# A change to a kernel

A Trainium2 kernel in Tile for eight cores. Each change is traced through the code before it is run; then its result is given, and at the end why.

## The inputs

From the reference program:

~~~python
D_MODEL = 1024
BATCH = 1
SEQ = 256
DEPTH = 2
N_A_LAYERS = DEPTH // 2
N_B_LAYERS = DEPTH - N_A_LAYERS
D_FF = 2816
A_HEADS = 8
A_KEY_DIM = 128
A_VAL_DIM = D_MODEL // A_HEADS
A_FORGET_DIM = A_HEADS * A_KEY_DIM
A_VAL_WIDTH = A_HEADS * A_VAL_DIM
A_IN_WIDTH = 2 * A_FORGET_DIM + 2 * A_VAL_WIDTH
A_CHUNK = 64
B_WINDOWS = (128, 512, 2048)
B_DILATIONS = (1, 4, 16)
B_GROUPS = 3
B_HEADS = 16
B_HEAD_DIM = D_MODEL // B_HEADS
B_QKV_WIDTH = B_GROUPS * B_HEADS * B_HEAD_DIM
B_BLOCK = 128
NUM_BUCKETS = 32
MAX_DISTANCE = 2048
EPS = 1e-6
kernel_name = 'yoco_hgrn2_dilated_macaron'
_drawn_inputs = setup_float32
def setup_float32(seed: int = 0) -> dict:
    key = jax.random.key(0)
    ks = jax.random.split(key, 16)
    def dense(k, shape, fan_in):
        return jax.random.normal(k, shape, jnp.float32) * fan_in ** -0.5
    def gain(k, shape):
        return 1.0 + 0.1 * jax.random.normal(k, shape, jnp.float32)
    return {
        'x': jax.random.normal(ks[0], (BATCH, SEQ, D_MODEL), jnp.float32),
        'norm_gain': gain(ks[1], (DEPTH, 3, D_MODEL)),
        'ffn_w_in': dense(ks[2], (DEPTH, 2, D_MODEL, 2 * D_FF), D_MODEL),
        'ffn_w_out': dense(ks[3], (DEPTH, 2, D_FF, D_MODEL), D_FF),
        'a_w_in': dense(ks[4], (N_A_LAYERS, D_MODEL, A_IN_WIDTH), D_MODEL),
        'a_lb_logits': 0.5 * jax.random.normal(ks[5], (N_A_LAYERS + 1, A_FORGET_DIM), jnp.float32),
        'a_out_gain': gain(ks[6], (N_A_LAYERS, A_VAL_DIM)),
        'a_w_out': dense(ks[7], (N_A_LAYERS, A_VAL_WIDTH, D_MODEL), A_VAL_WIDTH),
        'kv_norm': gain(ks[8], (D_MODEL,)),
        'w_kv': dense(ks[9], (D_MODEL, 2 * B_QKV_WIDTH), D_MODEL),
        'k_gain': gain(ks[10], (B_GROUPS, B_HEAD_DIM)),
        'b_w_q': dense(ks[11], (N_B_LAYERS, D_MODEL, B_QKV_WIDTH), D_MODEL),
        'b_q_gain': gain(ks[12], (N_B_LAYERS, B_GROUPS, B_HEAD_DIM)),
        'b_w_o': dense(ks[13], (N_B_LAYERS, B_HEADS * B_HEAD_DIM, D_MODEL), B_HEADS * B_HEAD_DIM),
        'rel_bias': 0.5 * jax.random.normal(ks[14], (NUM_BUCKETS, B_GROUPS * B_HEADS), jnp.float32),
    }
def setup_float32(seed=0):
    import zlib
    import numpy as np
    out = dict(_drawn_inputs(seed))
    spreads = {}
    factors = {'kv_norm': 2.856, 'k_gain': 3.849, 'b_q_gain': 4.094}
    for name, (base, spread) in spreads.items():
        noise = np.random.default_rng([zlib.crc32(name.encode()), seed]).standard_normal(out[name].shape)
        drawn = base * np.exp(spread * noise) if base else spread * noise
        out[name] = __import__('jax').numpy.asarray(drawn.astype(out[name].dtype))
    for name, factor in factors.items():
        out[name] = (out[name] * factor).astype(out[name].dtype)
    return out
def setup_inputs():
    return {k: jnp.asarray(v).astype(jnp.bfloat16) for k, v in setup_float32(0).items()}
~~~

## The kernel

This version passes the check below.

~~~python
import math
import numpy as np
import ml_dtypes
import concourse.bass as bass
from concourse import mybir
BF = mybir.dt.bfloat16
HF = mybir.dt.float16
F32 = mybir.dt.float32
U16 = mybir.dt.uint16
AF = mybir.ActivationFunctionType
ALU = mybir.AluOpType
AX = mybir.AxisListType
EPS = 1e-6
NEG = -1.0e30
WIN = (128, 512, 2048)
DIL = (1, 4, 16)
SHARD = ("core_a", "core_b", "hbm")
MT = ((0, 128), (128, 128), (256, 96))
def input_shard_spec():
    return {
        "ffn_w_out": (None, None, SHARD, None),
        "a_w_out": (None, None, SHARD),
        "b_w_o": (None, None, SHARD),
    }
def _bucket(dist):
    dist = np.asarray(dist, np.int32)
    large = 16 + (np.log(np.maximum(dist, 1) / 16) / math.log(2048 / 16) * 16).astype(np.int32)
    large = np.minimum(large, 31)
    return np.where(dist < 16, dist, large).astype(np.int32)
def _consts():
    I = np.eye(128, dtype=np.float32)
    blk = np.arange(128) // 64
    s = np.arange(128)
    same = (s[:, None] // 32) == (s[None, :] // 32)
    tri = (same & (s[None, :] >= s[:, None])).astype(np.float32)
    cm = (s[:, None] // 32 == np.arange(4)[None, :]).astype(np.float32)
    cm = np.repeat(cm[:, :, None], 128, axis=2).reshape(128, 512)
    cols = [I, 0.5 * I, I[::-1], np.ones((128, 128)), np.full((128, 128), 1.0 / 128),
            (blk[:, None] == blk[None, :]) / 64.0, tri, cm]
    main = np.concatenate(cols, axis=1).astype(ml_dtypes.bfloat16)
    j = np.arange(384)
    dist = 255 - j
    oh = np.zeros((32, 384), np.float32)
    ok = dist >= 0
    oh[_bucket(np.clip(dist, 0, 255))[ok], j[ok]] = 1.0
    mask = np.zeros((6, 384), np.float32)
    for g in range(3):
        bad = (dist < 0) | (dist > WIN[g]) | (dist % DIL[g] != 0)
        mask[2 * g:2 * g + 2, bad] = NEG
    small = np.zeros((32, 384 + 768), np.uint16)
    small[:, 0:384] = oh.astype(ml_dtypes.bfloat16).view(np.uint16)
    small[0:6, 384:] = mask.astype(np.float32).view(np.uint16)
    return main, small.view(ml_dtypes.bfloat16)
class _Ev:
    def __init__(self, t=None, eng=None):
        self.t, self.eng = t, eng
    def set(self, o):
        self.t, self.eng = o.t, o.eng
class _Order:
    HOP = 0.2
    SAME = {"DVE": 0.12, "ACT": 0.05}
    def __init__(self, slots):
        self.clk = {e: 0.0 for e in ("PE", "DVE", "ACT", "POOL", "SP")}
        self.free_at = {k: [0.0] * n for k, n in slots.items()}
        self.fibers = []
        self.table = "silu"
        self.bias = [0.0, 0.0]
        self.half = 0
    def add(self, gen, prio=0.0, half=None):
        f = [gen, None, prio, self.half if half is None else half]
        self.fibers.append(f)
        self._step(f, None)
    def _step(self, f, val):
        outer, self.half = self.half, f[3]
        try:
            f[1] = f[0].send(val) if f[1] is not None else next(f[0])
        except StopIteration:
            self.fibers.remove(f)
        self.half = outer
    def free(self, pool, ev):
        self.free_at[pool].append(ev.t + self.HOP)
    def run(self):
        while self.fibers:
            best = None
            for f in self.fibers:
                eng, dur, deps, pool, tab, bulk = (tuple(f[1]) + (None, None, 0.0)[len(f[1]) - 3:])[:6]
                if any(d.t is None for d in deps):
                    continue
                st = self.clk[eng]
                if pool:
                    if not self.free_at[pool]:
                        continue
                    st = max(st, min(self.free_at[pool]))
                for d in deps:
                    st = max(st, d.t + (self.SAME.get(eng, 0.0) if d.eng == eng else self.HOP))
                sw = tab is not None and tab != self.table
                key = st + f[2] + self.bias[f[3]] + (1.0 if sw else 0.0) + bulk
                if best is None or key < best[0] - 1e-9:
                    best = (key, st + (1.3 if sw else 0.0), f, eng, dur, pool, tab)
            assert best is not None, "streams wait for each other"
            _, st, f, eng, dur, pool, tab = best
            if pool:
                self.free_at[pool].remove(min(self.free_at[pool]))
            if tab is not None:
                self.table = tab
            ev = _Ev(st + dur, eng)
            ev.gap = st - self.clk[eng]
            self.clk[eng] = st + dur
            self._step(f, ev)
def kernel(tc, ins, outs):
    nc = tc.nc
    out = outs[0]
    pe, dve, act, pool_e, sp = nc.tensor, nc.vector, nc.scalar, nc.gpsimd, nc.sync
    ET = mybir.EngineType
    c_main, c_small = _consts()
    t_main = nc.inline_tensor(c_main, name="c_main")
    t_small = nc.inline_tensor(c_small, name="c_small")
    bias_dram = nc.dram_tensor("bias_scratch", (6, 384), BF, kind="Internal")
    S = _Order({"mm": 5, "red": 3})
    MM = 0.075
    BULK = 0.06
    URGENT = -0.15
    XLAT = 1.8
    with tc.sbuf_pool(name="big", bufs=1) as P, \
            tc.sbuf_pool(name="wts", bufs=3) as PW, \
            tc.psum_pool(name="mm", bufs=5) as Pmm, \
            tc.psum_pool(name="red", bufs=3) as Pred, \
            tc.manual_schedule(engines={ET.PE, ET.Activation, ET.DVE, ET.Pool, ET.SP}):
        pid = sp.partition_id()
        o352 = sp.snap(pid * 352)
        o128 = sp.snap(pid * 128)
        o2 = sp.snap(pid * 2)
        early = PW.tile([128, 5632], BF, name="wi")
        xt = early[:, 0:2048].rearrange("p (h d) -> p h d", h=2)
        xs = P.tile([128, 2, 128], BF, name="xs")
        cst = P.tile([128, 7 * 128 + 512], BF, name="cst")
        rows = P.tile([6, 128], BF, name="rows")
        rowsb = P.tile([8, 128], BF, name="rowsb")
        rows0 = P.tile([8, 128], BF, name="rows0")
        csm = P.tile([32, 1152], BF, name="csm")
        oh = csm[:, 0:384]
        mrow = csm[0:6, 384:1152].bitcast(F32)
        rel = P.tile([32, 3, 2], BF, name="rel")
        x2 = ins["x"][0]
        ng = ins["norm_gain"]
        act.dma_start(out=cst[:, 0:128], in_=t_main[:, 0:128])
        sp.dma_start(out=xt[:, 0], in_=x2[0:128, :])
        act.dma_start(out=rows0[:, :], in_=ng[0, 0].rearrange("(k p) -> k p", p=128))
        act.dma_start(out=xt[:, 1], in_=x2[128:256, :])
        WI = {}
        WO = {}
        depth = [3]
        chain = []
        def wdma(metered, out, in_):
            i = sp.dma_start(out=out, in_=in_)
            if metered and len(chain) >= depth[0]:
                tc.add_manual_dep(i.ins, chain[-depth[0]].ins.name,
                                  mybir.DependencyInfo(mybir.DependencyClass.Sync, mybir.DependencyReason.DATA),
                                  reason="pace")
            chain.append(i)
        def load_wi(l, j, n, metered=True):
            w = PW.tile([128, 8, 2, 352], BF, name="wi")
            v = ins["ffn_w_in"][l, j].rearrange("(k p) (t f) -> p k t f", p=128, t=2)
            for k in range(0, 8, n):
                for t in range(2 if n > 1 else 1):
                    if n > 1:
                        wdma(metered, w[:, k:k + n, t], v[:, k:k + n, t, bass.ds(o352, 352)])
                    else:
                        wdma(metered, w[:, k], v[:, k, :, bass.ds(o352, 352)])
            WI[l, j] = w
        def load_wo(l, j, metered=True):
            w = PW.tile([128, 3, 1024], BF, name="wo")
            v = ins["ffn_w_out"][l, j]
            wdma(metered, w[:, 0, :], v[0:128])
            wdma(metered, w[:, 1, :], v[128:256])
            wdma(metered, w[0:96, 2, :], v[256:352])
            WO[l, j] = w
        load_wi(0, 0, 1, False)
        act.dma_start(out=cst[:, 128:1408], in_=t_main[:, 128:1408])
        sp.dma_start(out=xs[:], in_=x2.rearrange("(h p) d -> p h d", p=128)[:, :, bass.ds(o128, 128)])
        sp.dma_start(out=rows[:, :], in_=ng.rearrange("a b d -> (a b) d")[:, bass.ds(o128, 128)])
        load_wo(0, 0, False)
        rowl = P.tile([2, 128], BF, name="rowl")
        sp.dma_start(out=rowl[:, :], in_=ins["a_lb_logits"][:, bass.ds(o128, 128)])
        WA = P.tile([128, 8, 4, 128], BF, name="WA", tag="WA")
        va = ins["a_w_in"][0].rearrange("(k p) (t f) -> p k t f", p=128, t=4)
        for k in range(4):
            wdma(True, WA[:, k], va[:, k, :, bass.ds(o128, 128)])
        sp.dma_start(out=rowsb[0:1, :], in_=ins["kv_norm"][bass.ds(o128, 128)].unsqueeze(0))
        for k in range(4, 6):
            wdma(True, WA[:, k], va[:, k, :, bass.ds(o128, 128)])
        sp.dma_start(out=rowsb[1:2, :], in_=ins["a_out_gain"][0].unsqueeze(0))
        sp.dma_start(out=rowsb[2:5, :].rearrange("p (a d) -> p a d", a=2),
                     in_=ins["k_gain"][:, :].unsqueeze(1).to_broadcast([3, 2, 64]))
        for k in range(6, 8):
            wdma(True, WA[:, k], va[:, k, :, bass.ds(o128, 128)])
        sp.dma_start(out=rowsb[5:8, :].rearrange("p (a d) -> p a d", a=2),
                     in_=ins["b_q_gain"][0].unsqueeze(1).to_broadcast([3, 2, 64]))
        WAO = P.tile([128, 8, 128], BF, name="WAO")
        vo = ins["a_w_out"][0].rearrange("(k p) c -> p k c", p=128)
        wdma(True, WAO[:, 0:4], vo[:, 0:4])
        wdma(True, WAO[:, 4:8], vo[:, 4:8])
        sp.dma_start(out=csm[:], in_=t_small[:])
        sp.dma_start(out=rel[:], in_=ins["rel_bias"].rearrange("b (g h) -> b g h", g=3)[:, :, bass.ds(o2, 2)])
        WKV = P.tile([128, 8, 6, 128], BF, name="WKV")
        WQ = P.tile([128, 8, 3, 128], BF, name="WQ", tag="WA")
        WBO = P.tile([128, 8, 128], BF, name="WBO")
        depth[0] = 2
        load_wi(0, 1, 4)
        load_wo(0, 1)
        load_wi(1, 0, 4)
        load_wo(1, 0)
        def late_loads():
            src = bass.AP(tensor=bias_dram, offset=0, ap=[[1, 128], [384, 6], [1, 256]])
            vk = ins["w_kv"].rearrange("(k p) (t f) -> p k t f", p=128, t=6)
            for k in range(8):
                wdma(True, WKV[:, k], vk[:, k, :, bass.ds(o128, 128)])
                if k == 2:
                    sp.dma_start(out=bias_dram[:, :], in_=brow[:])
            vq = ins["b_w_q"][0].rearrange("(k p) (t f) -> p k t f", p=128, t=3)
            for t in range(3):
                for k in range(0, 8, 4):
                    wdma(True, WQ[:, k:k + 4, t], vq[:, k:k + 4, t, bass.ds(o128, 128)])
            sp.dma_start(out=bt[:], in_=src)
            vb = ins["b_w_o"][0].rearrange("(k p) c -> p k c", p=128)
            wdma(True, WBO[:, 0:4], vb[:, 0:4])
            wdma(True, WBO[:, 4:8], vb[:, 4:8])
            load_wi(1, 1, 4)
            load_wo(1, 1)
        ident = cst[:, 0:128]
        ident_half = cst[:, 128:256]
        flip = cst[:, 256:384]
        ones = cst[:, 384:512]
        tri = cst[:, 768:896].bitcast(U16)
        cmask = cst[:, 896:1408].rearrange("p (c e) -> p c e", c=4)
        ones_mean = P.tile([128, 1], F32, name="ones_mean")
        dve.memset(ones_mean[:], 1.0 / (1024.0 * 16.0))
        guard = P.tile([128, 4, 33], F32, name="guard")
        pool_e.memset(guard[:], 1e-36)
        pool_e.memset(guard[:, :, 0:1], 1.0)
        vxs = [P.tile([128, 128, 4], HF, name=f"vx{h}") for h in range(2)]
        for h in range(2):
            pool_e.memset(vxs[h][:], 0.0)
        fpad = [P.tile([128, 4, 33], F32, name=f"fpad{h}") for h in range(2)]
        for h in range(2):
            pool_e.memset(fpad[h][:], 0.0)
        vt = P.tile([128, 2, 3, 2, 128], HF, name="vt")
        pool_e.memset(vt[:], 0.0)
        khat = P.tile([128, 3, 256], HF, name="khat")
        qz = [P.tile([128, 2, 3, 128], HF, name=f"qz{h}") for h in range(2)]
        ptm = [P.tile([128, 128], HF, name=f"ptm{h}") for h in range(2)]
        for h in range(2):
            pool_e.memset(qz[h][:], 0.0)
            pool_e.memset(ptm[h][:], 0.0)
        identf = P.tile([128, 128], F32, name="identf")
        dve.tensor_copy(identf[:], ident)
        pl4 = [P.tile([128, 128, 4], F32, name=f"pl4{h}") for h in range(2)]
        for h in range(2):
            pool_e.memset(pl4[h][:], 0.0)
        mhalf = P.tile([128, 1], F32, name="mhalf")
        pool_e.memset(mhalf[:], -0.5)
        pre0 = P.tile([128, 1], F32, name="pre0")
        def rsq(src, dst):
            pool_e.tensor_tensor(dst, src, mhalf[:], ALU.pow)
        def addeps(src):
            pool_e.tensor_scalar(src, src, EPS, None, ALU.add)
        POW = 0.52
        cols = P.tile([128, 6], F32, name="cols")
        colsb = P.tile([128, 8], F32, name="colsb")
        coll = P.tile([128, 2], F32, name="coll")
        cols0 = P.tile([128, 8], F32, name="cols0")
        def gcol(i):
            return cols[:, i:i + 1] if i < 6 else colsb[:, i - 6:i - 5]
        lbp = P.tile([128, 4], F32, name="lbp")
        lbn = P.tile([128, 1], F32, name="lbn")
        qk_gain = P.tile([128, 3], F32, name="qk_gain")
        bt = P.tile([128, 6, 256], BF, name="bt")
        brow = P.tile([6, 384], BF, name="brow")
        ev_cols = _Ev()
        ev_bt = _Ev()
        ev_c0 = _Ev()
        ev_colsb = _Ev()
        ev_lb = _Ev()
        ev_exp = _Ev()
        NS = 40
        recv_tiles = []
        def rt(shape, dt, name):
            t = P.tile(shape, dt, name=name)
            recv_tiles.append(t)
            return t
        RA = {}
        for h in range(2):
            for st in range(4):
                RA["a2a", st, h] = RA["a2a", st - 2, h] if st > 1 else rt([128, 8, 128], HF, f"ra2a{st}{h}")
            for st in range(2):
                RA["o", st, h] = rt([128, 8, 128], HF, f"ro{st}{h}")
            for st in range(5):
                RA["x", st, h] = rt([128, 8, 128], HF, f"rx{st}{h}")
                RA["ss", st, h] = rt([128, 128], F32, f"rss{st}{h}")
            RA["kv", h] = rt([128, 8, 128], HF, f"rkv{h}")
            RA["fin", h] = rt([128, 8, 128], BF, f"rfin{h}")
        with tc.collective(replica_groups=[list(range(8))], shared_outs=[t[:] for t in recv_tiles],
                           sems=NS) as cc:
            sems = iter(cc.sems)
            def bcast(dst, src, **kw):
                s = next(sems)
                inc = cc.remote_dma_broadcast_einops(dst, src, remote_sem=s, **kw)
                cc.wait_inc(s, inc, acquire=[dst])
            def W(name, h, shape, dt, bufs=1):
                return P.tile(shape, dt, name=f"{name}{h}", bufs=bufs)
            class H:
                pass
            HS = [H(), H()]
            E_khat = [_Ev(), _Ev()]
            E_vt = [_Ev(), _Ev()]
            zstate = {}
            E_z = [_Ev(), _Ev()]
            def warm(ps, e):
                for _ in range(min(6, int((e.gap - 0.3) / 0.45))):
                    pe.matmul(ps, ident, cst[:, 256:256 + ps.shape[1]], start=True, stop=True)
            def setup():
                e = yield ("PE", 0.1, [_Ev(11.5, "SP")], "red")
                ptr = Pred.tile([128, 6], BF, name="red")
                pe.transpose(ptr[:], rows[:], ident[0:6, 0:6])
                e = yield ("DVE", 0.1, [e])
                dve.tensor_copy(cols[:], ptr[:])
                S.free("red", e)
                ev_cols.set(e)
                e = yield ("PE", 0.1, [_Ev(13.0, "SP")], "red")
                ptr = Pred.tile([128, 2], BF, name="red")
                pe.transpose(ptr[:], rowl[:], ident[0:2, 0:2])
                e = yield ("DVE", 0.2, [e])
                dve.tensor_copy(coll[:], ptr[:])
                S.free("red", e)
                dve.tensor_sub(lbp[:, 0:1], coll[:, 0:1], coll[:, 1:2])
                e = yield ("ACT", 0.2, [e])
                act.activation(lbp[:, 1:2], lbp[:, 0:1], AF.Tanh, scale=0.5)
                e = yield ("DVE", 0.4, [e])
                dve.tensor_scalar(lbp[:, 2:3], lbp[:, 1:2], -0.25, 0.25, ALU.mult, ALU.add)
                dve.tensor_scalar(lbp[:, 3:4], lbp[:, 2:3], -1.0, 1.0, ALU.mult, ALU.add)
                dve.tensor_scalar(lbn[:], lbp[:, 2:3], -1.0, None, ALU.mult)
                ev_lb.set(e)
                S.add(bias(), 0.8)
            def bias():
                e = yield ("PE", 0.1, [_Ev(25.0, "SP")], "red")
                ptr = Pred.tile([128, 8], BF, name="red")
                pe.transpose(ptr[:], rowsb[:], ident[0:8, 0:8])
                e = yield ("DVE", 0.25, [e])
                dve.tensor_copy(colsb[:], ptr[:])
                S.free("red", e)
                dve.scalar_tensor_tensor(qk_gain[:], colsb[:, 2:5], 0.125, colsb[:, 5:8], ALU.mult, ALU.mult)
                ev_colsb.set(e)
                e = yield ("PE", 0.2, [_Ev(32.0, "SP")], "mm")
                pb = Pmm.tile([6, 384], F32, name="mm")
                pe.matmul(pb[:], rel[:].rearrange("b g h -> b (g h)"), oh, start=True, stop=True)
                e = yield ("DVE", 0.45, [e])
                dve.tensor_add(brow[:], pb[:], mrow)
                S.free("mm", e)
                e = yield ("SP", 0.5, [e])
                late_loads()
                ev_bt.set(_Ev(60.0, "DVE"))
            def preload(e, table, fn):
                e = yield ("ACT", 0.1, [e], None, table)
                if table == "exp":
                    ev_exp.set(e)
                t = P.tile([128, 1], F32, name=f"pre{table}")
                if table == "exp":
                    act.preload_act_table_set("natural_log_exp_and_others")
                else:
                    act.activation(t[:], mhalf[:], fn)
            def start(h):
                o = HS[h]
                ex = _Ev((2.4, 3.2)[h], "SP")
                o.er = _Ev()
                o.erg = _Ev()
                S.add(rstart(h, ex), -0.2 if h == 0 else 0.3)
                ecst = _Ev(3.0, "SP")
                if h == 0:
                    e = yield ("PE", 0.1, [ecst], "red")
                    ptr = Pred.tile([128, 8], BF, name="red")
                    pe.transpose(ptr[:], rows0[:], ident[0:8, 0:8])
                    e = yield ("DVE", 0.1, [e])
                    dve.tensor_copy(cols0[:], ptr[:])
                    S.free("red", e)
                    ev_c0.set(e)
                ec0 = ev_c0
                x0 = P.tile([128, 8, 128], HF, name=f"x0{h}")
                exs = []
                for b in range(2):
                    e = yield ("PE", 0.43, [ex, ecst], "mm")
                    pt = Pmm.tile([128, 4, 128], BF, name="mm")
                    for k in range(4):
                        pe.transpose(pt[:, k], xt[:, h, (4 * b + k) * 128:(4 * b + k + 1) * 128], ident)
                    if b and h:
                        ea = yield ("ACT", 1.0, [e, ec0])
                        for k in range(4):
                            act.activation(x0[:, 4 + k], pt[:, k], AF.Copy, scale=cols0[:, 4 + k:5 + k])
                    else:
                        ea = yield ("DVE", 0.6, [e, ec0])
                        dve.tensor_mul(x0[:, 4 * b:4 * b + 4], pt[:], cols0[:, 4 * b:4 * b + 4].unsqueeze(2).to_broadcast([128, 4, 128]))
                    S.free("mm", ea)
                    exs.append(ea)
                o.x, o.ex = x0, exs[1] if exs[1].t > exs[0].t else exs[0]
            def rstart(h, ex):
                e = yield ("ACT", 1.0, [ex])
                junk = early[:, 2048 + 1024 * h:3072 + 1024 * h]
                ss0 = P.tile([128, 1], F32, name=f"ss0{h}")
                act.activation(junk, xt[:, h], AF.Square, scale=1.0 / 32, accum_out=ss0[:])
                e = yield ("POOL", POW, [e])
                rcs = W("rcss", h, [128, 1], F32)
                addeps(ss0[:])
                rsq(ss0[:], rcs[:])
                e_rc = _Ev(e.t, e.eng)
                e_rc.rcs = rcs
                yield from rbcast(h, e_rc)
            def rbcast(h, e_rc):
                o = HS[h]
                e = yield ("PE", 0.43, [e_rc], "red")
                pr3 = Pred.tile([128, 512], F32, name="red")
                warm(pr3[:], e)
                pr3 = pr3[:, 0:128]
                pe.matmul(pr3, e_rc.rcs[:].to_broadcast([128, 128]), identf[:], start=True, stop=True)
                e = yield ("ACT", 0.16, [e])
                rb = W("rb", h, [128, 128], F32)
                act.copy(rb[:], pr3)
                S.free("red", e)
                o.rb = rb
                o.er.set(e)
            def rchain(h, st, ess, e_rc):
                o = HS[h]
                e = yield ("PE", 0.1, [ess], "red")
                pr2 = Pred.tile([128, 1], F32, name="red")
                pe.matmul(pr2[:], RA["ss", st, h][:], ones_mean[:], start=True, stop=True)
                e = yield ("DVE", 0.07, [e])
                a = W(f"ra{st}", h, [128, 1], F32)
                dve.tensor_scalar(a[:], pr2[:], EPS, None, ALU.add)
                S.free("red", e)
                e_rc.a = a
                e_rc.ea.set(e)
                e = yield ("POOL", POW, [e])
                rcs = W(f"rcs{st}", h, [128, 1], F32)
                rsq(a[:], rcs[:])
                e_rc.rcs = rcs
                e_rc.set(e)
                yield from rbcast(h, e_rc)
            def residual(h):
                o = HS[h]
                exs = _Ev(11.0, "SP")
                e = yield ("PE", 0.1, [exs], "red")
                pt = Pred.tile([128, 128], BF, name="red")
                pe.transpose(pt[:], xs[:, h], ident)
                e = yield ("DVE", 0.2, [e])
                r0 = P.tile([128, 128], F32, name=f"res{h}", bufs=2)
                dve.tensor_copy(r0[:], pt[:])
                S.free("red", e)
                o.resid = r0
                yield from regain(h, 1, e, o.erg)
            def regain(h, gi, e, ev):
                o = HS[h]
                e = yield ("DVE", 0.14, [e, ev_cols])
                rg = W("rg", h, [128, 128], F32)
                dve.tensor_scalar(rg[:], o.resid[:], gcol(gi), None, ALU.mult)
                o.rg = rg
                ev.set(e)
            def post(pr, e, h, st, gi, gnext, kv=False):
                o = HS[h]
                e1 = yield ("DVE", 0.46, [e, o.erg], None, None, URGENT)
                pay = W("pay", h, [128, 128], HF)
                dve.scalar_tensor_tensor(pay[:], pr, gcol(gi), o.rg[:], ALU.mult, ALU.add)
                xnew = P.tile([128, 128], F32, name=f"res{h}", bufs=2)
                dve.tensor_add(xnew[:], pr, o.resid[:])
                S.free("red", e1)
                o.resid = xnew
                eb = yield ("POOL", 0.06, [_Ev(e1.t - 0.2, "DVE")])
                dst = RA["x", st, h]
                bcast(dst[:], pay[:], repeat="R p f -> S p R f")
                o.x, o.ex = dst, _Ev(eb.t + XLAT, "DMA")
                o.er = _Ev()
                e = yield ("DVE", 0.2, [e1], None, None, URGENT)
                sq = W("sq", h, [128, 128], HF)
                dve.tensor_mul(sq[:], xnew[:], xnew[:])
                e2 = yield ("PE", 0.06, [e], "red", None, URGENT)
                pssw = Pred.tile([128, 512], F32, name="red")
                warm(pssw[:], e2)
                pss = pssw[:, 0:128]
                pe.matmul(pss, ones, sq[:], start=True, stop=True)
                e = yield ("ACT", 0.16, [e2], None, None, URGENT)
                srow = W("srow", h, [16, 128], F32)
                act.copy(srow[:], pss[0:16])
                S.free("red", e)
                eb = yield ("POOL", 0.06, [e])
                bcast(RA["ss", st, h][:], srow[:], repeat="R p f -> S (R p) f")
                o.e_rc = _Ev()
                o.e_rc.ea = _Ev()
                S.add(rchain(h, st, _Ev(eb.t + XLAT - 0.3, "DMA"), o.e_rc), -0.4)
                if kv:
                    e = yield ("DVE", 0.2, [e1])
                    pay2 = W("pay2", h, [128, 128], HF)
                    dve.tensor_scalar(pay2[:], xnew[:], gcol(6), None, ALU.mult)
                    eb = yield ("POOL", 0.06, [e])
                    bcast(RA["kv", h][:], pay2[:], repeat="R p f -> S p R f")
                    S.add(kvproj(h, _Ev(eb.t + XLAT, "DMA"), o.e_rc), 0.0)
                if gnext is not None:
                    o.erg = _Ev()
                    S.add(regain(h, gnext, e1, o.erg), 0.3)
            def ffn(l, j, h, st, gi, gnext, kv=False, last=False):
                o = HS[h]
                wi, wo = WI[l, j], WO[l, j]
                x, ex, er = o.x, o.ex, o.er
                first = (l, j) == (0, 0)
                hb = W("hb", h, [128, 3, 128], HF)
                ehb = [_Ev(), _Ev(), _Ev()]
                def glu(m, pg, e):
                    M = MT[m][1]
                    e1 = yield ("DVE", 0.2, [e, er])
                    gr = W("gr", h, [128, 128], F32, 2)
                    dve.tensor_mul(gr[0:M], pg[0:M, 0], o.rb[0:M])
                    e2 = yield ("ACT", 0.2, [e1], None, "silu")
                    sg = W("sg", h, [128, 128], HF, 2)
                    act.activation(sg[0:M], gr[0:M], AF.Silu)
                    if m == 2 and (l, j, h) == (1, 0, 1):
                        S.add(preload(e2, "exp", AF.Exp))
                    e3 = yield ("DVE", 0.2, [e1])
                    ur = W("ur", h, [128, 128], HF, 2)
                    dve.tensor_mul(ur[0:M], pg[0:M, 1], o.rb[0:M])
                    S.free("mm", e3)
                    e4 = yield ("DVE", 0.14, [e2, e3])
                    dve.tensor_mul(hb[0:M, m], ur[0:M], sg[0:M])
                    ehb[m].set(e4)
                if first and h == 0:
                    pgs = []
                    for m, (c0, M) in enumerate(MT):
                        yield ("PE", 0.0, [ex], "mm")
                        pgs.append(Pmm.tile([128, 2, 128], F32, name="mm"))
                    for k in range(8):
                        e = yield ("PE", 6 * MM, [ex, _Ev(4.2 + 0.55 * k, "DMA")])
                        for m, (c0, M) in enumerate(MT):
                            for t in range(2):
                                pe.matmul(pgs[m][0:M, t], wi[:, k, t, c0:c0 + M], x[:, k],
                                          start=(k == 0 and t == 0), stop=k == 7, skip_group_check=True)
                    for m in range(3):
                        S.add(glu(m, pgs[m], e))
                else:
                    for m, (c0, M) in enumerate(MT):
                        e = yield ("PE", 8 * MM, [ex, _Ev(8.6 if first else 0.0, "DMA")], "mm", None, BULK)
                        pg = Pmm.tile([128, 2, 128], F32, name="mm")
                        warm(pg[:].rearrange("p a b -> p (a b)"), e)
                        for t in range(2):
                            if t:
                                e = yield ("PE", 8 * MM, [ex], None, None, BULK)
                            for k in range(8):
                                pe.matmul(pg[0:M, t], wi[:, k, t, c0:c0 + M], x[:, k], start=k == 0, stop=k == 7)
                        S.add(glu(m, pg, e))
                pos = []
                for b in range(2):
                    yield ("PE", 0.0, [ehb[0]], "mm")
                    pos.append(Pmm.tile([128, 4, 128], F32, name="mm"))
                eo = [None, None]
                for m, (c0, M) in enumerate(MT):
                    for b in range(2):
                        e = yield ("PE", (0.27 if last else 4 * MM), [ehb[m]], None, None, 0.03)
                        if last:
                            pe.matmul(pos[b][:].rearrange("p a b -> p (a b)"), hb[0:M, m],
                                      wo[0:M, m, b * 512:(b + 1) * 512], start=m == 0, stop=m == 2)
                        else:
                            for s in range(4):
                                c = (4 * b + s) * 128
                                pe.matmul(pos[b][:, s], wo[0:M, m, c:c + 128], hb[0:M, m],
                                          start=(m == 0 and s == 0), stop=m == 2, skip_group_check=True)
                        eo[b] = e
                part = W("part", h, [128, 8, 128], HF)
                ea = yield ("DVE", 0.6, [eo[0]])
                dve.tensor_copy(part[:, 0:4], pos[0][:])
                S.free("mm", ea)
                eb = yield ("ACT", 0.48, [eo[1]])
                act.copy(part[:, 4:8], pos[1][:])
                S.free("mm", eb)
                dst = RA["a2a", sta[l, j], h]
                et = yield ("POOL", 0.06, [ea, eb])
                bcast(dst[:], part[:], rearrange="R P S F -> S P R F")
                if last:
                    e = yield ("PE", 0.2, [], "red")
                    prt = Pred.tile([128, 128], F32, name="red")
                    pe.transpose(prt[:], o.resid[:], identf[:])
                    e = yield ("ACT", 0.2, [e])
                    rT = W("rT", h, [128, 128], F32)
                    act.copy(rT[:], prt[:])
                    S.free("red", e)
                er_ = yield ("PE", 8 * MM, [_Ev(et.t + XLAT, "DMA")], "red")
                prw = Pred.tile([128, 512], F32, name="red")
                warm(prw[:], er_)
                pr = prw[:, 0:128]
                for r in range(8):
                    pe.matmul(pr, ident_half, dst[:, r], start=r == 0, stop=r == 7)
                if not last:
                    yield from post(pr, er_, h, st, gi, gnext, kv=kv)
                    return
                e = yield ("DVE", 0.2, [er_])
                fs = W("fs", h, [128, 128], BF)
                dve.tensor_add(fs[:], pr, rT[:])
                S.free("red", e)
                e = yield ("POOL", 0.06, [e])
                fd = RA["fin", h]
                bcast(fd[:], fs[:], repeat="R p f -> S p R f")
                e = yield ("SP", 0.5, [_Ev(e.t + XLAT, "DMA")])
                sp.dma_start(out=out[0, h * 128:(h + 1) * 128, :].rearrange("p (r f) -> p r f", r=8), in_=fd[:])
            sta = {(0, 0): 0, (0, 1): 1, (1, 0): 2, (1, 1): 3}
            def hgrn(h):
                o = HS[h]
                x, ex, er, e_rc = o.x, o.ex, o.er, o.e_rc
                ef = yield ("PE", 8 * MM, [ex], "mm", None, BULK)
                pm = Pmm.tile([128, 2, 128], F32, name="mm")
                warm(pm[:].rearrange("p a b -> p (a b)"), ef)
                for i, t in enumerate((1, 0)):
                    if i:
                        ef = yield ("PE", 8 * MM, [ex], None, None, BULK)
                    for k in range(8):
                        pe.matmul(pm[:, i], WA[:, k, t], x[:, k], start=k == 0, stop=k == 7)
                ev = yield ("PE", 4 * 0.13, [ex], "mm", None, BULK)
                pv = Pmm.tile([128, 2, 128], F32, name="mm")
                for k in range(8):
                    if k == 4:
                        ev = yield ("PE", 4 * 0.13, [ex], None, None, BULK)
                    pe.matmul(pv[:], x[:, k], WA[:, k, 2:4], start=k == 0, stop=k == 7)
                vb = W("vb", h, [128, 128], HF)
                sg = W("hsg", h, [128, 128], HF)
                e_v, e_vx = _Ev(), _Ev()
                vx = vxs[h]
                def vside():
                    e = yield ("ACT", 0.25, [ev, e_rc])
                    act.activation(vb[:], pv[:, 0], AF.Copy, scale=e_rc.rcs[:])
                    e_v.set(e)
                    e2 = yield ("ACT", 0.25, [ev, e_rc], None, "silu")
                    act.activation(sg[:], pv[:, 1], AF.Silu, scale=e_rc.rcs[:])
                    S.free("mm", e2)
                    for c in range(4):
                        e3 = yield ("POOL", 0.33, [e])
                        cs = slice(32 * c, 32 * c + 32)
                        pool_e.tensor_copy(vx[cs, :, c], vb[cs, :])
                    e_vx.set(e3)
                S.add(vside(), 0.1)
                e = yield ("DVE", 0.2, [ef, er])
                fr = W("fr", h, [128, 128], F32)
                dve.tensor_mul(fr[:], pm[:, 0], o.rb[:])
                eT = yield ("ACT", 0.2, [e])
                T = W("T", h, [128, 128], F32)
                act.activation(T[:], fr[:], AF.Tanh, scale=0.5)
                e = yield ("DVE", 0.2, [e])
                qr = W("qr", h, [128, 128], F32)
                dve.tensor_mul(qr[:], pm[:, 1], o.rb[:])
                S.free("mm", e)
                eq = yield ("ACT", 0.2, [e], None, "silu")
                sq = W("hq", h, [128, 128], F32)
                act.activation(sq[:], qr[:], AF.Silu)
                ekk = yield ("ACT", 0.39, [eT, ev_lb])
                kk = W("kk", h, [128, 128], F32)
                act.activation(kk[:], T[:], AF.Identity, bias=lbp[:, 2:3], scale=lbn[:])
                e = yield ("DVE", 0.7, [eT, ev_lb])
                f = fpad[h]
                dve.tensor_scalar(f[:, :, 1:33], T[:].rearrange("p (c t) -> p c t", c=4), lbp[:, 2:3], lbp[:, 3:4],
                                  ALU.mult, ALU.add)
                cp = W("cp", h, [128, 4, 33], F32)
                dve.tensor_tensor_scan(cp[:].rearrange("p c t -> p (c t)"), f[:].rearrange("p c t -> p (c t)"),
                                       guard[:].rearrange("p c t -> p (c t)"), 1.0, ALU.mult, ALU.max)
                cpv = cp[:, :, 1:33]
                epl = _Ev()
                S.add(decay(epl, e, cp, h), 0.2)
                kh = W("kh", h, [128, 128], BF)
                rc = W("hrc", h, [128, 128], F32)
                e1 = yield ("DVE", 0.46, [e])
                dve.reciprocal(rc[:, 0:64].rearrange("p (c t) -> p c t", c=2), cpv[:, 0:2])
                e2 = yield ("DVE", 0.46, [e])
                dve.reciprocal(rc[:, 64:128].rearrange("p (c t) -> p c t", c=2), cpv[:, 2:4])
                ek = yield ("DVE", 0.25, [e1, e2, ekk])
                dve.tensor_mul(kh[:], kk[:], rc[:])
                eqh = yield ("DVE", 0.2, [eq])
                qh = W("qh", h, [128, 128], BF)
                dve.tensor_mul(qh[:].rearrange("p (c t) -> p c t", c=4), sq[:].rearrange("p (c t) -> p c t", c=4), cpv)
                e = yield ("PE", 0.06, [ek], "red")
                pk = Pred.tile([128, 128], BF, name="red")
                pe.transpose(pk[:], kh[:], ident)
                es = yield ("PE", 0.06, [eqh, ek], "red")
                psc = Pred.tile([128, 128], F32, name="red")
                pe.matmul(psc[:], kh[:], qh[:], start=True, stop=True)
                ekT = yield ("ACT", 0.16, [e])
                khT = W("khT", h, [128, 128], BF)
                act.copy(khT[:], pk[:])
                S.free("red", ekT)
                eu = yield ("PE", 0.22, [ekT, e_vx], "mm")
                pu = Pmm.tile([128, 128, 4], F32, name="mm")
                warm(pu[:].rearrange("p a b -> p (a b)"), eu)
                pe.matmul(pu[:].rearrange("p a b -> p (a b)"), khT[:], vx[:].rearrange("p a b -> p (a b)"), start=True, stop=True)
                ep = yield ("DVE", 0.2, [es])
                dve.copy_predicated(ptm[h][:], tri, psc[:])
                S.free("red", ep)
                epo = yield ("PE", 0.06, [ep, e_v], "mm")
                po = Pmm.tile([128, 128], F32, name="mm")
                pe.matmul(po[:], ptm[h][:], vb[:], start=True, stop=False, skip_group_check=True)
                if h == 1:
                    eu = yield ("PE", 0.06, [eu, E_z[0]])
                    pe.matmul(pu[:, :, 0], ident_half, zstate["y"][:], start=False, stop=True, skip_group_check=True)
                    epo = yield ("PE", 0.06, [epo, E_z[0]])
                    pe.matmul(po[0:32, :], qh[:, 0:32], zstate["y"][:], start=False, stop=False,
                              skip_group_check=True)
                ey = yield ("DVE", 1.12, [eu, epl])
                ys = W("ys", h, [128, 128, 4], HF)
                dve.tensor_tensor_scan(ys[:].rearrange("p v c -> p (v c)"), pu[:].rearrange("p v c -> p (v c)"),
                                       pl4[h][:].rearrange("p v c -> p (v c)"), 0.0, ALU.add, ALU.mult)
                epo = yield ("PE", 0.2, [ey, epo])
                for c in range(1, 4):
                    pe.matmul(po[32 * c:32 * c + 32, :], qh[:, 32 * c:32 * c + 32], ys[:, :, c - 1],
                              start=False, stop=c == 3, skip_group_check=True)
                if h == 0:
                    S.add(carry(pu, ys, cp, ey))
                else:
                    S.free("mm", ey)
                e = yield ("ACT", 0.25, [epo])
                junk = W("hj", h, [128, 128], F32)
                oss = W("oss", h, [128, 1], F32)
                act.activation(junk[:], po[:], AF.Square, scale=128.0 ** -0.5, accum_out=oss[:])
                ept = yield ("DVE", 0.26, [epo])
                pt = W("opt", h, [128, 128], HF)
                dve.tensor_mul(pt[:], po[:], sg[:])
                S.free("mm", ept)
                e = yield ("POOL", POW + 0.25, [e])
                orc = W("orc", h, [128, 1], F32)
                addeps(oss[:])
                rsq(oss[:], orc[:])
                e = yield ("ACT", 0.2, [e])
                odg = W("odg", h, [128, 128], HF)
                act.activation(odg[:], ident, AF.Copy, scale=orc[:])
                e = yield ("PE", 0.06, [e], "red")
                pp = Pred.tile([128, 512], F32, name="red")
                warm(pp[:], e)
                pp = pp[:, 0:128]
                pe.matmul(pp, pt[:], odg[:], start=True, stop=True)
                e = yield ("ACT", 0.25, [e, ev_colsb])
                pay = W("opay", h, [128, 128], HF)
                act.activation(pay[:], pp, AF.Copy, scale=gcol(7))
                S.free("red", e)
                dst = RA["o", 0, h]
                e = yield ("POOL", 0.06, [e])
                bcast(dst[:], pay[:], repeat="R p f -> S p R f")
                yield from outproj(WAO, dst, e, h, 1, 2, 3)
            def decay(epl, e, cp, h):
                e = yield ("ACT", 0.45, [e])
                act.copy(pl4[h][:, :, 0:3], cp[:, 0:3, 32].unsqueeze(1).to_broadcast([128, 128, 3]))
                epl.set(e)
            def carry(pu, ys, cp, ey):
                e = yield ("PE", 0.06, [ey])
                pe.matmul(pu[:, :, 3], ident_half, ys[:, :, 2], start=False, stop=True, skip_group_check=True)
                e = yield ("ACT", 0.25, [e])
                zstate["y"] = W("y3", 0, [128, 128], HF)
                act.activation(zstate["y"][:], pu[:, :, 3], AF.Copy, scale=cp[:, 3, 32:33])
                S.free("mm", e)
                E_z[0].set(e)
            def outproj(w, src, e, h, st, gi, gnext):
                e = yield ("PE", 8 * MM, [_Ev(e.t + XLAT, "DMA")], "red")
                prw = Pred.tile([128, 512], F32, name="red")
                warm(prw[:], e)
                pr = prw[:, 0:128]
                for r in range(8):
                    pe.matmul(pr, w[:, r], src[:, r], start=r == 0, stop=r == 7)
                yield from post(pr, e, h, st, gi, gnext)
            def headnorm(pm, e, e_rc, tag, on_act):
                e1 = yield ("ACT", 0.4, [e])
                sq = W("hnsq", tag, [128, 6, 64], F32)
                act.activation(sq[:].rearrange("p a b -> p (a b)"), pm[:], AF.Square, scale=0.125)
                e1 = yield ("DVE", 0.5, [e1])
                s6 = W("hns", tag, [128, 6], F32)
                dve.tensor_reduce(s6[:], sq[:], AX.X, ALU.add)
                e2 = yield ("DVE", 0.07, [e_rc.ea])
                ea = W("hne", tag, [128, 1], F32)
                dve.tensor_scalar(ea[:], e_rc.a[:], EPS, None, ALU.mult)
                r6 = W("hnr", tag, [128, 6], F32)
                if on_act:
                    e1 = yield ("ACT", 0.35, [e1, e2, ev_exp], None, "exp")
                    a6 = W("hna", tag, [128, 6], F32)
                    act.activation(a6[:], s6[:], AF.Ln, bias=ea[:])
                    act.activation(r6[:], a6[:], AF.Exp, scale=-0.5)
                else:
                    e1 = yield ("DVE", 0.07, [e1, e2])
                    a6 = W("hna", tag, [128, 6], F32)
                    dve.tensor_scalar(a6[:], s6[:], ea[:], None, ALU.add)
                    e1 = yield ("POOL", 1.32, [e1])
                    pool_e.tensor_tensor(r6[:], a6[:], mhalf[:].to_broadcast([128, 6]), ALU.pow)
                e1 = yield ("DVE", 0.46, [e1])
                qn = W("hnq", tag, [128, 6, 64], HF)
                dve.tensor_mul(qn[:], pm[:].rearrange("p (a b) -> p a b", a=6),
                               r6[:].unsqueeze(2).to_broadcast([128, 6, 64]))
                S.free("mm", e1)
                e2 = yield ("PE", 0.17, [e1], "mm")
                pT = Pmm.tile([128, 3, 128], F32, name="mm")
                warm(pT[:].rearrange("p a b -> p (a b)"), e2)
                for g in range(3):
                    pe.matmul(pT[:, g], qn[:, 2 * g:2 * g + 2].rearrange("p a b -> p (a b)"), ident,
                              start=True, stop=True)
                return pT, e2
            def kvproj(h, ex, fut):
                e_rc = fut
                x = RA["kv", h]
                ek = yield ("PE", 4 * 0.2, [ex, _Ev(60.5, "DMA")], "mm", None, BULK - 0.02)
                pk = Pmm.tile([128, 384], F32, name="mm")
                for k in range(8):
                    if k == 4:
                        ek = yield ("PE", 4 * 0.2, [ex], None, None, BULK - 0.02)
                    pe.matmul(pk[:], x[:, k], WKV[:, k, 0:3], start=k == 0, stop=k == 7)
                S.add(khead(h, pk, ek, e_rc))
                ev = yield ("PE", 4 * 0.2, [ex, _Ev(60.5, "DMA")], "mm", None, BULK)
                pv = Pmm.tile([128, 3, 2, 64], F32, name="mm")
                for k in range(8):
                    if k == 4:
                        ev = yield ("PE", 4 * 0.2, [ex], None, None, BULK)
                    pe.matmul(pv[:], x[:, k], WKV[:, k, 3:6], start=k == 0, stop=k == 7)
                e = yield ("ACT", 0.6, [ev, e_rc])
                for hh in range(2):
                    act.activation(vt[:, h, :, hh, 64 * hh:64 * hh + 64], pv[:, :, hh], AF.Copy, scale=e_rc.rcs[:])
                S.free("mm", e)
                E_vt[h].set(e)
            def khead(h, pk, ek, e_rc):
                pT, e = yield from headnorm(pk, ek, e_rc, f"k{h}", False)
                e1 = yield ("ACT", 0.6, [e])
                for g in range(3):
                    act.activation(khat[:, g, h * 128:(h + 1) * 128], pT[:, g], AF.Copy, scale=qk_gain[:, g:g + 1])
                S.free("mm", e1)
                E_khat[h].set(e1)
            def attn(h):
                o = HS[h]
                x, ex, e_rc = o.x, o.ex, o.e_rc
                kw = 128 * (h + 1)
                nt = h + 1
                n = 3 * kw
                e = yield ("PE", 4 * 0.2, [ex], "mm", None, BULK)
                pq = Pmm.tile([128, 384], F32, name="mm")
                warm(pq[:], e)
                for k in range(8):
                    if k == 4:
                        e = yield ("PE", 4 * 0.2, [ex], None, None, BULK)
                    pe.matmul(pq[:], x[:, k], WQ[:, k], start=k == 0, stop=k == 7)
                pT, e = yield from headnorm(pq, e, e_rc, f"q{h}", True)
                e1 = yield ("ACT", 0.3, [e])
                act.copy(qz[h][0:64, 0], pT[0:64])
                e2 = yield ("ACT", 0.35, [e])
                act.copy(qz[h][64:128, 1], pT[64:128])
                S.free("mm", e2)
                ppv_box = []
                done = _Ev()
                for hh in range(2):
                    S.add(head(h, hh, (e1, e2)[hh], ppv_box, done), (-0.5 if hh == 0 else -0.35) if h == 1 else 0.0)
                e = yield ("ACT", 0.16, [done])
                pay = W("apay", h, [128, 128], HF)
                act.copy(pay[:], ppv_box[0][:])
                S.free("red", e)
                dst = RA["o", 1, h]
                e = yield ("POOL", 0.06, [e])
                bcast(dst[:], pay[:], repeat="R p f -> S p R f")
                yield from outproj(WBO, dst, e, h, 4, 5, None)
            def head(h, hh, eq, box, done):
                kw = 128 * (h + 1)
                nt = h + 1
                n = 3 * kw
                deps = [eq, ev_bt] + E_khat[0:nt]
                groups = [(0, 1, 2)] if h == 0 else [(0, 1), (2,)]
                pool = "mm"
                pr = W("pr", f"{h}{hh}" if h == 0 else "1", [128, n], HF, 1 if h == 0 else 2)
                nmx = W("nm", f"{h}{hh}", [128, 4], F32)
                sm = W("sm", f"{h}{hh}", [128, 4], F32)
                tiles = []
                for gi, gs in enumerate(groups):
                    e = yield ("PE", 2 * len(gs) * MM * nt, deps, pool)
                    ps = Pmm.tile([128, 512], F32, name="mm")
                    warm(ps[:, 0:512], e)
                    for i, g in enumerate(gs):
                        sl = ps[:, i * kw:(i + 1) * kw]
                        pe.matmul(sl, flip, bt[:, 2 * g + hh, 256 - kw:256], start=True, stop=False)
                        pe.matmul(sl, qz[h][:, hh, g], khat[:, g, 0:kw], start=False, stop=True)
                    tiles.append((ps, len(gs) * kw))
                    e = yield ("DVE", 0.1 + len(gs) * kw * 0.00105, [e])
                    dve.tensor_reduce(nmx[:, gi:gi + 1], ps[:, 0:len(gs) * kw], AX.X, ALU.max, negate=True)
                nm = nmx[:, 0:1]
                if len(groups) == 2:
                    e = yield ("DVE", 0.07, [e])
                    nm = nmx[:, 2:3]
                    dve.tensor_tensor(nm, nmx[:, 0:1], nmx[:, 1:2], ALU.min)
                off = 0
                for gi, (ps, w) in enumerate(tiles):
                    e = yield ("ACT", 0.15 + w * 0.00084, [e], None, "exp")
                    act.activation(pr[:, off:off + w], ps[:, 0:w], AF.Exp, bias=nm, accum_out=sm[:, gi:gi + 1])
                    S.free(pool, e)
                    off += w
                if h == 1 and hh == 1:
                    S.add(preload(e, "silu", AF.Silu))
                e = yield ("DVE", 0.07 * len(groups) + 0.13, [e])
                if len(groups) == 2:
                    dve.tensor_add(sm[:, 0:1], sm[:, 0:1], sm[:, 1:2])
                dve.reciprocal(sm[:, 3:4], sm[:, 0:1])
                dg = W("dg", f"{h}{hh}", [128, 128], HF)
                dve.tensor_scalar(dg[:], ident, sm[:, 3:4], None, ALU.mult)
                sT = W("sT", f"{hh}", [128, 6, 128], HF)
                for j in range(nt):
                    ep = yield ("PE", 3 * MM, [e], "mm")
                    pT = Pmm.tile([128, 3, 128], F32, name="mm")
                    warm(pT[:].rearrange("p a b -> p (a b)"), ep)
                    for i in range(3):
                        c = (3 * j + i) * 128
                        pe.matmul(pT[:, i], pr[:, c:c + 128], dg[:], start=True, stop=True)
                    if (j + hh) % 2:
                        ec = yield ("ACT", 0.4, [ep])
                        act.copy(sT[:, 3 * j:3 * j + 3], pT[:])
                    else:
                        ec = yield ("DVE", 0.46, [ep])
                        dve.tensor_copy(sT[:, 3 * j:3 * j + 3], pT[:])
                    S.free("mm", ec)
                    if not box:
                        yield ("PE", 0.0, [], "red")
                        if not box:
                            box.append(Pred.tile([128, 128], F32, name="red"))
                            box.append(0)
                        else:
                            S.free("red", _Ev(0.0, "PE"))
                    e3 = yield ("PE", 3 * MM, [ec] + E_vt[0:nt])
                    for i in range(3):
                        q = 3 * j + i
                        g, kt = q // nt, q % nt
                        pe.matmul(box[0][:], vt[:, kt, g, hh], sT[:, q], start=box[1] == 0,
                                  stop=box[1] == 6 * nt - 1)
                        box[1] += 1
                    if box[1] == 6 * nt:
                        done.set(e3)
            def stream(h):
                if h == 1:
                    yield ("PE", 0.0, [_Ev(4.6, "SP")])
                yield from start(h)
                S.add(residual(h), -0.5)
                yield from ffn(0, 0, h, 0, 1, 2)
                yield from hgrn(h)
                yield from ffn(0, 1, h, 2, 3, 4, kv=True)
                yield from ffn(1, 0, h, 3, 4, 5)
                if h == 1:
                    S.bias[1] = -0.15
                yield from attn(h)
                yield from ffn(1, 1, h, 5, 5, None, last=True)
            act.activation(pre0[:], mhalf[:], AF.Silu)
            S.clk["ACT"] = 4.4
            S.add(stream(0))
            S.add(setup(), -0.3)
            S.add(stream(1), half=1)
            S.run()
~~~

## The check

Each version is built for the chip and then run in the instruction-level simulator with its race detector on. The run must end, and the outputs must be finite and agree with the reference within bounds. A version can fail by a data race, a semaphore race, a deadlock, NaN or inf, wrong values, a read of memory that it has not written, or a refusal by the build. The simulator fills memory that was never written with NaN and refuses most reads of bytes that still belong to an earlier tile. Tile gives a tile its slot at its first write; tiles of one tag take their slots in the order in which the code first writes them, while other ready work may be reordered; a deadlock over slots is found when the kernel is built.

## Change 1, to the kernel above

~~~diff
--- before.py
+++ after.py
@@ -464,7 +464,7 @@
                 ev.set(e)
             def post(pr, e, h, st, gi, gnext, kv=False):
                 o = HS[h]
-                e1 = yield ("DVE", 0.46, [e, o.erg], None, None, URGENT)
+                e1 = yield ("DVE", 0.46, [e, o.erg])
                 pay = W("pay", h, [128, 128], HF)
                 dve.scalar_tensor_tensor(pay[:], pr, gcol(gi), o.rg[:], ALU.mult, ALU.add)
                 xnew = P.tile([128, 128], F32, name=f"res{h}", bufs=2)
~~~

### Trace

1. Hunk, single: in `post`, the first yield goes from `("DVE", 0.46, [e, o.erg], None, None, URGENT)` to `("DVE", 0.46, [e, o.erg])`. No instruction, tile, tag, shape or semaphore is edited. Only a scheduler request changes. It precedes the write of `pay`, the write of `xnew` and `S.free("red", e1)`.

2. Does the shorter tuple still unpack? `run` builds `(tuple(f[1]) + (None, None, 0.0)[len(f[1]) - 3:])[:6]`. Length 3 gives the slice `[0:]`, so pool None, tab None, bulk 0.0. Before, length 6 gave the slice `[3:]`, empty, with bulk -0.15. So `key` for this step rises by 0.15 and nothing else moves. Duration and deps are equal.

3. The effect is emission order: another DVE step within 0.15 of it may now go first, and later clocks shift. Since the kernel sits in `manual_schedule`, the question is whether some order rests on the key alone and not on an event.

4. `pr` and the "red" slots. `post` runs 5 times per half (st 0 to 4). First trip: `pr` is filled by 8 matmuls whose event is `e`, and both readers are emitted in the same step before `S.free`. A later e1 holds the slot a little longer. A tile in the model is taken only if `free_at["red"]` has an entry, so its slot's last reader is already emitted. Can three holders stall? A waiting `pr` needs only `o.erg`, set by `regain`, which itself takes no slot; on the first trip `residual` and `setup` each take a "red" slot ahead of it and free it through DVE. `rchain` and `rbcast` free theirs through DVE or ACT. The two attention boxes hold at most 2 of 3 and need only mm slots, except that a head which found its box empty may have to take one more "red" slot, which it frees at once if the other head has filled the box. So the assert is not reached here.

5. `res{h}`, bufs=2. r0 is slot 1, the first `xnew` slot 2, and the second `xnew` needs r0's slot. r0's readers are `regain` and the first `tensor_add`. The wait on `o.erg` puts `regain` first, and `sq` and `pay2` are read inside `post` before `stream` can go on. On the last trip gnext is None, and the final transpose reads `o.resid`. Order by events, not keys.

6. `rg`, bufs=1: the new `regain` is added after e1, hence after `pay` read the old one. `pay`, bufs=1: the next write comes a whole stage later, after the `bcast` was emitted. `rb`: its old readers, the `glu` fibers or `hgrn`, precede the `post` that feeds the next `rbcast`.

7. Could `ur` with bufs=2 lock DVE against itself, with `ur` of m=2 emitted before `hb` of m=0? In the first ffn with h=0 three `pg` tiles finish together. From zero: gr0 0.0, gr1 0.2, gr2 0.4, ur0 0.6, ur1 0.8; silu0 ends at 0.6, so hb0 is ready at 0.92. At 1.0 hb0 and ur2 tie, and `key < best[0] - 1e-9` keeps the earlier fiber, hb0. That is close, but half 0 has not reached any `post` by then, so the edit does not touch it. In later ffns the `pg` tiles are 16*MM = 1.2 apart, and under a DVE backlog ties again favour the older `glu`.

8. Orders by constants: `kvproj` reads WKV on `_Ev(60.5, "DMA")`, while `late_loads` is emitted from an SP step at about 33. A shift of tenths does not cross that. `ev_bt` is set only after `late_loads`. `sT` has a tag per hh shared by both halves, bufs=1. Head h=1 must not write before head h=0 finished reading; the printed lines give only half 0's lead in time there, and `S.bias[1]` is -0.15. The lead comes from a later start and from `E_z[0]`, and a 0.15 key is small beside it. This stays a slight doubt.

9. Cross-core. 18 broadcasts per half make 36 of `NS = 40`, each with its own semaphore, and all cores emit one program. `RA["a2a", 2]` reuses buffer 0, but its sender has received x of st 0 from every core, sent after that core's reads of buffer 0.

10. `warm` counts may change through `e.gap`. Each warm writes a fresh tile before the first `start=True` matmul. The Trainium skill's PSUM page says `first_mm` clears the bits and overwrites, so the sums are unaffected.

11. Weighing: only a priority moves; data and slots are tied by events. The riskiest new order is e1's later emission against the reuse of `res{h}`, closed by `[e, o.erg]`. The residual risk is a slot cycle from a shifted greedy order, as with `sT`. The forecast is a pass.

Verdict before the run: it passes the check (chance of passing: 93 in 100).

### Result

The version deadlocked.

~~~text
concourse.bass_interp.DeadlockException: Deadlock detected!
Tile sT1_1699 (needed by I-1712, InstTensorCopy from kernel.py::909) is waiting for a slot of tag 'sT1' (without tag= or offset=, a tile's tag is its name) of pool 'big' (bufs=1); all of that tag's slots are held by sT1_1636.
If the tiles on a line above must be live at the same time, raise bufs= for their tag or give some of them another tag.
Core 0, ins I-1716, InstMatmult from kernel.py::925 deadlocked waiting for instruction I-1712, InstTensorCopy from kernel.py::909 to complete in instruction I-1716
Core 0, ins I-1717, InstMatmult from kernel.py::925 deadlocked waiting for instruction I-1712, InstTensorCopy from kernel.py::909 to complete in instruction I-1717
Core 0, ins I-1717, InstMatmult from kernel.py::925 deadlocked waiting for instruction I-1716, InstMatmult from kernel.py::925 to start in instruction I-1717
Core 0, ins I-1718, InstMatmult from kernel.py::925 deadlocked waiting for instruction I-1717, InstMatmult from kernel.py::925 to start in instruction I-1718
Core 0, ins I-1720, InstMatmult from kernel.py::906 deadlocked waiting for instruction I-1718, InstMatmult from kernel.py::925 to start in instruction I-1720
Core 0, ins I-1721, InstMatmult from kernel.py::906 deadlocked waiting for instruction I-1720, InstMatmult from kernel.py::906 to start in instruction I-1721
Core 0, ins I-1722, InstMatmult from kernel.py::906 deadlocked waiting for instruction I-1720, InstMatmult from kernel.py::906 to start in instruction I-1722
Core 0, ins I-1723, InstTensorCopy from kernel.py::912 deadlocked waiting for instruction I-1721, InstMatmult 
~~~

## Trying a fix

Step 8 named this fault as a doubt: `sT1_1699` and `sT1_1636` are the two halves' `hh` = 1 tiles in one slot. I-1716 to I-1718 read what copy I-1712 writes and wait for it, and in PE's in-order queue they are likely ahead of the holder's last reads. The halves need separate slots; `sT0` shares the slip.

~~~diff
--- before.py
+++ after.py
@@ -897,5 +897,8 @@
                 dg = W("dg", f"{h}{hh}", [128, 128], HF)
                 dve.tensor_scalar(dg[:], ident, sm[:, 3:4], None, ALU.mult)
-                sT = W("sT", f"{hh}", [128, 6, 128], HF)
+                if h == 0:
+                    sT = W("hnsq", ("q0", "k0")[hh], [128, 3, 128], HF)
+                else:
+                    sT = W("sT", f"{hh}", [128, 6, 128], HF)
                 for j in range(nt):
                     ep = yield ("PE", 3 * MM, [e], "mm")
~~~

Half 0 needs only three blocks, 768 bytes, and takes the 1536-byte slots of `hnsqq0` and `hnsqk0`, whose only reader, the `tensor_reduce` in `headnorm`, is emitted before either head starts. `sT0` and `sT1` then belong to half 1 alone, so no slot is shared across halves. No space is added and the emission order stays the same. The remaining risk is a second cycle beyond the cut message, which seems small. Chance of passing: 90 in 100.

The patched version passed the check.

The run confirms that separate slots for the two halves' `sT` tiles end the deadlock; the patched version was not run on a chip. The patch cures the fault and keeps change 1 whole. The placing of the holder's reads was a guess at left-out lines, and the run does not show which half held the slot. "no slot is shared across halves" is true only of `sT`: both halves share `mm` and `red`. `ur` (`bufs=2`), shared by the three `glu` fibers of one half, also rests on the greedy order: no event puts the `hb` product of `m` = 0 before the write of `ur` for `m` = 2. Step 7 works that case, and the patch leaves it as it was.

## Why change 1 failed

A tile takes its slot at its first write, and `bufs=1` gives one slot, by the check's rule. So every read of one half's tile has to be issued before the other half's first write, or PE's queue can close a cycle. `_Order` meters only `{"mm": 5, "red": 3}`. Before the change nothing but the greedy order protected `sT`; dropping `URGENT` shifted that order.

On a chip. The build stops while the instructions are being ordered, so no program exists and nothing reaches a chip.

The trace in hindsight. Step 8 had the right place: "`sT` has a tag per hh shared by both halves, bufs=1". It then reduced it to a slight doubt with "a 0.15 key is small beside it". It assumed a time lead from a later start and from `E_z[0]` that it did not measure, and weighed only `S.bias[1]`, leaving out `(-0.5 if hh == 0 else -0.35) if h == 1`; together half 1's heads gain 0.65 or 0.5. It also did not ask which event orders one half's reads of `sT` before the other half's first copy. The printed code has none: the deps of the copy are `[ep]`.

Step 11's "data and slots are tied by events" is therefore false for `sT`, and it ranks the reuse of `res{h}` as the riskiest new order. In step 7 the times are off: once `silu0` is picked at 0.4, the same tie rule puts `ur0` before `gr2`. Its conclusion that `hb0` precedes `ur2` still holds.

Printed code shows the hazard, which the first kernel has too. That the failing order arises needs the greedy schedule computed by hand, which step 8 did not try. The patched version makes that computation unnecessary for `sT`.

To carry over. When a change only shifts priorities in a hand-written issue-order model, list every tag shared by two streams that the model does not meter, and either give the streams separate slots or find an event that puts the earlier tile's last read before the later tile's first write. A lead in modelled time is not such an event; where only the greedy order protects the slot, that order has to be worked out again for the changed version.
